# A change to a kernel

A Trainium2 kernel in Tile for eight cores. Each change is traced through the code before it is run; then its result is given, and at the end why.

## The reference

~~~python
import math
import jax, jax.numpy as jnp
from jax import lax
import numpy as np
D_MODEL = 1024
BATCH = 1
SEQ = 1024
DEPTH = 1
DEC_BATCH = 1
DEC_SEQ = 4096
PAST_LEN = 128
HEAD_DIM = 64
N_HEADS = 8
KV_HEADS = 2
GROUP = N_HEADS // KV_HEADS
D_ATTN = N_HEADS * HEAD_DIM
D_KV = KV_HEADS * HEAD_DIM
D_CONV = D_MODEL // 2
CONV_GROUPS = 8
D_MIX = D_ATTN + D_CONV
WINDOW = 128
BLOCK = 128
KEY_SPAN = BLOCK + 2 * WINDOW
CONV_K = 31
CONV_PAD = (CONV_K - 1) // 2
PROJ_WIDTH = D_ATTN + 2 * D_KV + D_ATTN + 2 * D_CONV + D_CONV
SPLITS = (D_ATTN, D_ATTN + D_KV, D_ATTN + 2 * D_KV, 2 * D_ATTN + 2 * D_KV,
          2 * D_ATTN + 2 * D_KV + 2 * D_CONV)
EPS = 1e-6
NEG = -1e30
kernel_name = "hymba_swa_conformer_encoder"
def rms_norm(x, g):
    xf = x.astype(jnp.float32)
    y = xf * lax.rsqrt(jnp.mean(xf * xf, axis=-1, keepdims=True) + EPS)
    return (y * g.astype(jnp.float32)).astype(x.dtype)
def layer_norm(x, g, b):
    xf = x.astype(jnp.float32)
    mu = jnp.mean(xf, axis=-1, keepdims=True)
    var = jnp.mean(jnp.square(xf - mu), axis=-1, keepdims=True)
    y = (xf - mu) * lax.rsqrt(var + EPS)
    return (y * g.astype(jnp.float32) + b.astype(jnp.float32)).astype(x.dtype)
def alibi_slopes(n):
    return jnp.asarray([2.0 ** (-8.0 * (h + 1) / n) for h in range(n)], dtype=jnp.float32)
def windowed_gqa(q, k, v, sink):
    B, L, H, Dh = q.shape
    nblk = L // BLOCK
    qb = q.reshape(B, nblk, BLOCK, KV_HEADS, GROUP, Dh)
    kp = jnp.pad(k, ((0, 0), (WINDOW, WINDOW), (0, 0), (0, 0)))
    vp = jnp.pad(v, ((0, 0), (WINDOW, WINDOW), (0, 0), (0, 0)))
    scale = 1.0 / math.sqrt(Dh)
    slopes = alibi_slopes(N_HEADS).reshape(KV_HEADS, GROUP)[:, :, None, None]
    sk = sink.astype(jnp.float32).reshape(KV_HEADS, GROUP)[:, :, None, None]
    qi_idx = jnp.arange(BLOCK)[:, None]
    kj_idx = jnp.arange(KEY_SPAN)[None, :]
    dist = qi_idx - kj_idx + WINDOW
    adist = jnp.abs(dist)
    bias = -slopes * adist.astype(jnp.float32)
    def one_block(i):
        qi = lax.dynamic_index_in_dim(qb, i, axis=1, keepdims=False)
        ki = lax.dynamic_slice_in_dim(kp, i * BLOCK, KEY_SPAN, axis=1)
        vi = lax.dynamic_slice_in_dim(vp, i * BLOCK, KEY_SPAN, axis=1)
        s = jnp.einsum('bqkgd,bskd->bkgqs', qi, ki,
                       preferred_element_type=jnp.float32) * scale + bias
        key_pos = i * BLOCK - WINDOW + kj_idx
        valid = (adist <= WINDOW) & (key_pos >= 0) & (key_pos < L)
        s = jnp.where(valid, s, NEG)
        m = jnp.maximum(jnp.max(s, axis=-1, keepdims=True), sk)
        p = jnp.exp(s - m)
        denom = jnp.sum(p, axis=-1, keepdims=True) + jnp.exp(sk - m)
        w = (p / denom).astype(v.dtype)
        return jnp.einsum('bkgqs,bskd->bqkgd', w, vi)
    out = lax.map(one_block, jnp.arange(nblk))
    return jnp.transpose(out, (1, 0, 2, 3, 4, 5)).reshape(B, L, H * Dh)
def conformer_conv(u, dw_w, dw_b, ln_g, ln_b):
    val, gate = jnp.split(u, 2, axis=-1)
    h = val * jax.nn.sigmoid(gate)
    h = lax.conv_general_dilated(h, dw_w[:, None, :], window_strides=(1,),
                                 padding=[(CONV_PAD, CONV_PAD)],
                                 dimension_numbers=('NWC', 'WIO', 'NWC'),
                                 feature_group_count=D_CONV) + dw_b
    h = layer_norm(h, ln_g, ln_b)
    return jax.nn.silu(h)
def hybrid_layer(x, norm_g, w_in, sink, dw_w, dw_b, ln_g, ln_b, w_out):
    B, L, _ = x.shape
    h = rms_norm(x, norm_g)
    proj = h @ w_in
    q, k, v, g_attn, u_conv, g_conv = jnp.split(proj, SPLITS, axis=-1)
    q = q.reshape(B, L, N_HEADS, HEAD_DIM)
    k = k.reshape(B, L, KV_HEADS, HEAD_DIM)
    v = v.reshape(B, L, KV_HEADS, HEAD_DIM)
    attn = windowed_gqa(q, k, v, sink)
    conv = conformer_conv(u_conv, dw_w, dw_b, ln_g, ln_b)
    mix = jnp.concatenate([attn * jax.nn.silu(g_attn),
                           conv * jax.nn.silu(g_conv)], axis=-1)
    return x + mix @ w_out
def trunk(x, norm_g, w_in, attn_sink, dw_w, dw_b, conv_ln_g, conv_ln_b, w_out, final_g):
    for l in range(DEPTH):
        x = hybrid_layer(x, norm_g[l], w_in[l], attn_sink[l], dw_w[l], dw_b[l],
                         conv_ln_g[l], conv_ln_b[l], w_out[l])
    return rms_norm(x, final_g)
def setup_float32(seed: int = 0) -> dict:
    key = jax.random.key(0)
    ks = jax.random.split(key, 12)
    f32 = jnp.float32
    x_prompt = jax.random.normal(ks[0], (BATCH, SEQ, D_MODEL), f32)
    x_sample = jax.random.normal(ks[1], (DEC_BATCH, DEC_SEQ, D_MODEL), f32)
    norm_g = 1.0 + 0.02 * jax.random.normal(ks[2], (DEPTH, D_MODEL), f32)
    w_in = jax.random.normal(ks[3], (DEPTH, D_MODEL, PROJ_WIDTH), f32) * D_MODEL ** -0.5
    attn_sink = 0.5 * jax.random.normal(ks[4], (DEPTH, N_HEADS), f32)
    dw_w = jax.random.normal(ks[5], (DEPTH, CONV_K, D_CONV), f32) * CONV_K ** -0.5
    dw_b = 0.02 * jax.random.normal(ks[6], (DEPTH, D_CONV), f32)
    conv_ln_g = 1.0 + 0.02 * jax.random.normal(ks[7], (DEPTH, D_CONV), f32)
    conv_ln_b = 0.02 * jax.random.normal(ks[8], (DEPTH, D_CONV), f32)
    w_out = jax.random.normal(ks[9], (DEPTH, D_MIX, D_MODEL), f32) * D_MIX ** -0.5
    final_g = 1.0 + 0.02 * jax.random.normal(ks[10], (D_MODEL,), f32)
    return {"x_prompt": x_prompt, "x_sample": x_sample, "norm_g": norm_g, "w_in": w_in,
            "attn_sink": attn_sink, "dw_w": dw_w, "dw_b": dw_b, "conv_ln_g": conv_ln_g,
            "conv_ln_b": conv_ln_b, "w_out": w_out, "final_g": final_g}
def reference_float32(x_prompt, x_sample, norm_g, w_in, attn_sink, dw_w, dw_b, conv_ln_g, conv_ln_b,
              w_out, final_g):
    y_prompt = trunk(x_prompt, norm_g, w_in, attn_sink, dw_w, dw_b, conv_ln_g, conv_ln_b,
                     w_out, final_g)
    y_sample = trunk(x_sample, norm_g, w_in, attn_sink, dw_w, dw_b, conv_ln_g, conv_ln_b,
                     w_out, final_g)
    return (y_prompt, y_sample)
_drawn_inputs = setup_float32
def setup_float32(seed=0):
    import zlib
    import numpy as np
    out = dict(_drawn_inputs(seed))
    spreads = {}
    factors = {'norm_g': 6.787,
     'attn_sink': 8.0,
     'dw_b': 18.662,
     'conv_ln_g': 34.932,
     'conv_ln_b': 35.617,
     'final_g': 8.497}
    for name, (base, spread) in spreads.items():
        noise = np.random.default_rng([zlib.crc32(name.encode()), seed]).standard_normal(out[name].shape)
        drawn = base * np.exp(spread * noise) if base else spread * noise
        out[name] = __import__('jax').numpy.asarray(drawn.astype(out[name].dtype))
    for name, factor in factors.items():
        out[name] = (out[name] * factor).astype(out[name].dtype)
    return out
def setup_inputs():
    return {k: jnp.asarray(v).astype(jnp.bfloat16) for k, v in setup_float32(0).items()}
def reference(**inputs):
    out = reference_float32(**{k: v.astype(jnp.float32) for k, v in inputs.items()})
    return jax.tree.map(lambda v: v.astype(jnp.bfloat16), out)
~~~

## The kernel

This version passes the check below. Lines that stand in the diff are not repeated here, as marked.

~~~python
import numpy as np
from concourse import bass, mybir
BF = mybir.dt.bfloat16
F32 = mybir.dt.float32
ACT = mybir.ActivationFunctionType
ALU = mybir.AluOpType
D = 1024
NB = 5
T = NB * 128
EPS = 1e-6
SEG = (0, 544)
PADT = 704
GROUPS = [list(range(8))]
def input_shard_spec():
    ax = ("core_a", "core_b", "hbm")
    return {"x_prompt": (None, ax, None), "x_sample": (None, ax, None)}
def _tables():
    q = np.arange(128)[:, None]
    j = np.arange(384)[None, :]
    dist = np.abs(q - j + 128)
    far = np.where(dist <= 128, dist, 1e33).astype(np.float32)
# ... lines 22 to 29 stand in the diff
    V, G, A, PE, SP = nc.vector, nc.gpsimd, nc.scalar, nc.tensor, nc.sync
    ident_np, far_np, stack_np, edge_np = _tables()
    ident_d = nc.inline_tensor(ident_np, "k_ident")
    far_d = nc.inline_tensor(far_np, "k_far")
    stack_d = nc.inline_tensor(stack_np, "k_stack")
    edge_d = nc.inline_tensor(edge_np, "k_edge")
    w_in = ins["w_in"][0]
    w_out_d = ins["w_out"][0]
# ... lines 38 to 95 stand in the diff
        V.tensor_scalar(hprm[:], prm[:], 0.5, None, ALU.mult)
        sink = a.tile([128, 8], F32, name="sink")
# ... lines 98 to 113 stand in the diff
            V.tensor_scalar(wst[32 * j:32 * j + 32, :, :], dwT[:, :, j::4], 0.5, None, ALU.mult)
# ... lines 115 to 190 stand in the diff
        G.tensor_copy(kv[:, :, 5, :], kvr6[:, bass.ds(pid + 2, 1), :, 2, :].squeeze(1))
        G.tensor_copy(kv[:, :, 8, :], kvr6[:, bass.ds(pid + 2, 1), :, 0, :].squeeze(1))
        her6 = her[:].rearrange("p s (b e t) -> p s b e t", b=4, e=4)
        G.tensor_copy(h2[:, :, 544:559], her6[:, bass.ds(pid, 1), :, 2, 0:15].squeeze(1))
# ... lines 195 to 245 stand in the diff
            den = wk.tile([128, 8], F32, name="den")
            V.tensor_tensor(den[:], es[:], sm[:], ALU.add)
            V.tensor_scalar(den[:], den[:], 0.5, None, ALU.mult)
# ... lines 249 to 336 stand in the diff
            if tb < 4:
                dst = outs[1][0].rearrange("(r b p) f -> b p r f", r=8, b=4)[tb]
# ... lines 339 to 341 stand in the diff
~~~

## The check

Each version is built for the chip and then run in the instruction-level simulator with its race detector on. The run must end, and the outputs must be finite and agree with the reference within bounds. A version can fail by a data race, a semaphore race, a deadlock, NaN or inf, wrong values, a read of memory that it has not written, or a refusal by the build. The simulator fills memory that was never written with NaN and refuses most reads of bytes that still belong to an earlier tile. Tile gives a tile its slot at its first write; tiles of one tag take their slots in the order in which the code first writes them, while other ready work may be reordered; a deadlock over slots is found when the kernel is built.

## Change 1, to the kernel above

~~~diff
--- before.py
+++ after.py
@@ -22,8 +22,8 @@
     stack = (np.arange(128)[:, None] % 32 == np.arange(32)[None, :]).astype(np.float32)
     ident = np.eye(128, dtype=np.float32)
     edge = np.zeros((8, 2), np.float32)
-    edge[0, 0] = -1e30
-    edge[7, 1] = -1e30
+    edge[0, 0] = 1e33
+    edge[7, 1] = 1e33
     return ident, far, stack, edge
 def kernel(tc, ins, outs):
     nc = tc.nc
@@ -38,58 +38,108 @@
     pid = nc.partition_id()
     from contextlib import ExitStack
     with ExitStack() as top:
-        keep = top.enter_context(tc.sbuf_pool(name="keep", bufs=1))
-        x = keep.tile([128, NB, D], BF, name="x")
-        mixT = keep.tile([128, 8, T], BF, name="mixT")
-        w_out = keep.tile([128, 8, D], BF, name="w_out")
-        fg = keep.tile([128, D], BF, name="fg")
-        identf = keep.tile([128, 128], F32, name="identf")
-        ident = keep.tile([128, 128], BF, name="ident")
-        mhalf = keep.tile([128, 8], F32, name="mhalf")
+        a = top.enter_context(tc.sbuf_pool(name="a", bufs=1))
+        ov = top.enter_context(tc.sbuf_pool(name="ov", bufs=1))
+        wk = top.enter_context(tc.sbuf_pool(name="wk", bufs=2))
         psum = top.enter_context(tc.psum_pool(name="ps", bufs=2))
-        pA = ExitStack()
-        a = pA.enter_context(tc.sbuf_pool(name="a", bufs=1))
-        ov = pA.enter_context(tc.sbuf_pool(name="ov", bufs=1))
-        wk = pA.enter_context(tc.sbuf_pool(name="wk", bufs=2))
-        SP.dma_start(out=identf[:], in_=ident_d[:, :])
+        x = a.tile([128, NB, D], BF, name="x")
+        mixT = a.tile([128, 8, T], BF, name="mixT")
+        w_out = a.tile([128, 8, D], BF, name="w_out")
+        fg = a.tile([128, D], BF, name="fg")
+        ident = a.tile([128, 128], BF, name="ident")
+        mhalf = a.tile([128, 8], F32, name="mhalf")
+        gate = a.tile([128, 8, T], BF, name="gate")
+        hT = a.tile([128, 8, T], BF, name="hT")
+        qT = a.tile([128, 4, T], BF, name="qT")
+        kv = a.tile([128, 2, 9, 128], BF, name="kv")
+        h2 = a.tile([128, 4, PADT], BF, name="h2")
+        def over(shape, dt, name, offset):
+            return ov.tile(shape, dt, name=name, offset=offset)
+        identf = over([128, 128], F32, "identf", 74752)
+        kvr = over([128, 10, 768], BF, "kvr", 54272)
+        her = over([128, 10, 256], BF, "her", 16384)
+        A.dma_start(out=identf[:], in_=ident_d[:, :])
+        ng = a.tile([128, 8], BF, name="ng")
+        G.dma_start(out=ng[:], in_=ins["norm_g"][0].rearrange("(k p) -> p k", p=128))
         for tb in range(4):
             SP.dma_start(out=x[:, tb, :], in_=ins["x_sample"][0, tb * 128:(tb + 1) * 128, :])
         SP.dma_start(out=x[:, 4, :], in_=ins["x_prompt"][0])
-        cols = {"kv": (512, 256), "u": (1280, 1024), "q": (0, 512), "ga": (768, 512), "gc": (2304, 512)}
         w = {}
-        for name in ("kv", "u", "q", "gc", "ga"):
-            c0, n = cols[name]
-            off = {"u": 0, "kv": 16384, "q": 20480}.get(name)
-            w[name] = (a.tile([128, 8, n], BF, name="w_" + name) if off is None
-                       else ov.tile([128, 8, n], BF, name="w_" + name, offset=off))
-        ng = a.tile([128, 8], BF, name="ng")
-        G.dma_start(out=ng[:], in_=ins["norm_g"][0].rearrange("(k p) -> p k", p=128))
-        for name in ("kv", "u", "q", "gc", "ga"):
-            c0, n = cols[name]
-            for h in range(0, n, 512):
-                m = min(512, n - h)
-                SP.dma_start(out=w[name][:, :, h:h + m],
-                             in_=w_in[:, c0 + h:c0 + h + m].rearrange("(k p) n -> p k n", p=128))
-        far = a.tile([128, 384], F32, name="far")
-        G.dma_start(out=far[:], in_=far_d[:, :])
-        stackf = a.tile([128, 32], F32, name="stackf")
-        G.dma_start(out=stackf[:], in_=stack_d[:, :])
-        edge = a.tile([128, 2], F32, name="edge")
-        G.dma_start(out=edge[:], in_=edge_d[bass.ds(pid, 1), :].broadcast_to([128, 2]))
-        dw = a.tile([32, 512], BF, name="dw")
-        G.memset(dw[:], 0.0)
+        offs = {"kv": (512, 256, 16384), "u": (1280, 1024, 0), "ga": (768, 512, 37888), "q": (0, 512, 21504),
+                "gc": (2304, 512, 46080)}
+        for name, (c0, n, off) in offs.items():
+            w[name] = over([128, 8, n], BF, "w_" + name, off)
+        pieces = [("kv", 0, 256), ("u", 512, 512), ("u", 0, 512), ("ga", 0, 512), ("q", 0, 512), ("gc", 0, 512)]
+        for name, h, m in pieces:
+            c0 = offs[name][0]
+            SP.dma_start(out=w[name][:, :, h:h + m],
+                         in_=w_in[:, c0 + h:c0 + h + m].rearrange("(k p) n -> p k n", p=128))
+        SP.dma_start(out=w_out[:], in_=w_out_d.rearrange("(k p) n -> p k n", p=128))
+        V.memset(mhalf[:], -0.5)
+        for s in (0, 9):
+            V.memset(kvr[:, s, :], 0.0)
+        dw = over([32, 512], BF, "dw", 72704)
+        V.memset(dw[:], 0.0)
+        V.memset(h2[:, :, 542:544], 0.0)
+        V.memset(h2[:, :, 702:704], 0.0)
+        he = a.tile([128, 4, 4, 16], BF, name="he")
+        V.memset(he[:], 0.0)
+        onesm = a.tile([128, 128], BF, name="onesm")
+        V.memset(onesm[:], 1.0 / 512)
+        ones1 = a.tile([128, 128], BF, name="ones1")
+        V.memset(ones1[:], 1.0)
+        V.tensor_copy(ident[:], identf[:])
+        ngf = a.tile([128, 8], F32, name="ngf")
+        V.tensor_copy(ngf[:], ng[:])
+        ss = a.tile([128, NB], F32, name="ss")
+        rr = a.tile([128, NB], F32, name="rr")
+        kp = psum.tile([128, 512], F32, name="kp", tag="s", bufs=3)
+        vp = psum.tile([128, 512], F32, name="vp", tag="s", bufs=3)
+        kvp = psum.tile([128, 2, 128], F32, name="kvp", tag="s", bufs=3)
+        for tb in range(NB):
+            junk = wk.tile([128, D], BF, name="junk", tag="t1")
+            A.activation(junk[:], x[:, tb, :], ACT.Square, scale=1.0 / 32, accum_out=ss[:, tb:tb + 1])
+            V.tensor_scalar(ss[:, tb:tb + 1], ss[:, tb:tb + 1], EPS, None, ALU.add)
+            G.tensor_tensor(rr[:, tb:tb + 1], ss[:, tb:tb + 1], mhalf[:, 0:1], ALU.pow)
+            xn = wk.tile([128, D], BF, name="xn", tag="t2")
+            V.tensor_scalar(xn[:], x[:, tb, :], rr[:, tb:tb + 1], None, ALU.mult)
+            tp = psum.tile([128, 8, 128], BF, name="tp", tag="t")
+            for k in range(8):
+                PE.transpose(tp[:, k, :], xn[:, k * 128:(k + 1) * 128], ident[:])
+            tok = slice(tb * 128, (tb + 1) * 128)
+            V.tensor_tensor(hT[:, :, tok], tp[:], ngf[:].unsqueeze(2).broadcast_to([128, 8, 128]), ALU.mult)
+            ko = kp[:, tok] if tb < 4 else kvp[:, 0, :]
+            vo = vp[:, tok] if tb < 4 else kvp[:, 1, :]
+            for k in range(8):
+                PE.matmul(ko, w["kv"][:, k, 0:128], hT[:, k, tok], start=k == 0, stop=k == 7)
+            for k in range(8):
+                PE.matmul(vo, hT[:, k, tok], w["kv"][:, k, 128:256], start=k == 0, stop=k == 7)
+        A.copy(kv[:, 0, 1:5, :].rearrange("p b t -> p (b t)"), kp[:])
+        A.copy(kv[:, 1, 1:5, :].rearrange("p b t -> p (b t)"), vp[:])
+        A.copy(kv[:, :, 7, :], kvp[:])
+        kve = a.tile([128, 2, 3, 128], BF, name="kve")
+        for e, s in enumerate((7, 4, 1)):
+            V.tensor_copy(kve[:, :, e, :], kv[:, :, s, :])
+        with tc.collective(replica_groups=GROUPS, shared_outs=[kvr[:]], sems=1) as cc:
+            inc = cc.remote_dma_broadcast_einops(kvr[:, 1:9, :], kve[:].rearrange("p a b c -> p (a b c)"),
+                                                 remote_sem=cc.sems[0], repeat="R p f -> S p R f")
+            cc.wait_inc(cc.sems[0], inc, acquire=[kvr[:]])
         G.dma_start(out=dw[0:31, :], in_=ins["dw_w"][0])
         prm = a.tile([128, 3, 4], BF, name="prm")
         for i, nm in enumerate(("dw_b", "conv_ln_g", "conv_ln_b")):
             G.dma_start(out=prm[:, i, :], in_=ins[nm][0].rearrange("(b p) -> p b", p=128))
         sinkb = a.tile([128, 8], BF, name="sinkb")
         G.dma_start(out=sinkb[:], in_=ins["attn_sink"][0:1, :].broadcast_to([128, 8]))
+        stackf = a.tile([128, 32], F32, name="stackf")
+        G.dma_start(out=stackf[:], in_=stack_d[:, :])
+        far = over([128, 384], F32, "far", 69632)
+        G.dma_start(out=far[:], in_=far_d[:, :])
+        edge = a.tile([128, 2], F32, name="edge")
+        G.dma_start(out=edge[:], in_=edge_d[bass.ds(pid, 1), :].broadcast_to([128, 2]))
         G.dma_start(out=fg[:], in_=ins["final_g"][None, :].broadcast_to([128, D]))
-        SP.dma_start(out=w_out[:], in_=w_out_d.rearrange("(k p) n -> p k n", p=128))
-        V.tensor_copy(ident[:], identf[:])
-        G.memset(mhalf[:], -0.5)
-        ngf = a.tile([128, 8], F32, name="ngf")
-        V.tensor_copy(ngf[:], ng[:])
+        wq2 = over([128, 8, 4, 2, 64], BF, "wq2", 29696)
+        for g in range(2):
+            G.tensor_copy(wq2[:, :, :, g, :], w["q"][:, :, g * 256:(g + 1) * 256].rearrange("p k (i n) -> p k i n", i=4))
         prmf = a.tile([128, 3, 4], F32, name="prmf")
         V.tensor_copy(prmf[:], prm[:])
         hprm = a.tile([128, 3, 4], F32, name="hprm")
@@ -98,16 +148,9 @@
         V.tensor_copy(sink[:], sinkb[:])
         nsink = a.tile([128, 8], F32, name="nsink")
         V.tensor_scalar(nsink[:], sinkb[:], -1.0, None, ALU.mult)
-        onesm = a.tile([128, 128], BF, name="onesm")
-        G.memset(onesm[:], 1.0 / 512)
-        ones1 = a.tile([128, 128], BF, name="ones1")
-        G.memset(ones1[:], 1.0)
-        bias = a.tile([128, 8, 384], BF, name="bias")
-        for h in range(8):
-            G.tensor_scalar(bias[:, h, :], far[:], -(2.0 ** -(h + 1)), 0.0, ALU.mult, ALU.add)
         stack = a.tile([128, 32], BF, name="stack")
         V.tensor_copy(stack[:], stackf[:])
-        dwT = a.tile([32, 16, 32], BF, name="dwT")
+        dwT = over([32, 16, 32], BF, "dwT", 73728)
         V.transpose(dwT[:].rearrange("p a b -> p (a b)"), dw[:])
         wst = a.tile([128, 16, 8], BF, name="wst")
         for j in range(4):
@@ -115,76 +158,75 @@
         wc = a.tile([128, 128, 32], BF, name="wc")
         G.tensor_tensor(wc[:], stack[:].unsqueeze(1).broadcast_to([128, 128, 32]),
                         wst[:].rearrange("p a k -> p (a k)").unsqueeze(2).broadcast_to([128, 128, 32]), ALU.mult)
-        hT = a.tile([128, 8, T], BF, name="hT")
-        ss = a.tile([128, NB], F32, name="ss")
-        ms = a.tile([128, NB], F32, name="ms")
-        rr = a.tile([128, NB], F32, name="rr")
-        for tb in range(NB):
-            junk = wk.tile([128, D], BF, name="junk", tag="t1")
-            A.activation(junk[:], x[:, tb, :], ACT.Square, accum_out=ss[:, tb:tb + 1])
-            V.tensor_scalar(ms[:, tb:tb + 1], ss[:, tb:tb + 1], 1.0 / D, EPS, ALU.mult, ALU.add)
-            G.tensor_tensor(rr[:, tb:tb + 1], ms[:, tb:tb + 1], mhalf[:, 0:1], ALU.pow)
-            xn = wk.tile([128, D], BF, name="xn", tag="t2")
-            V.tensor_scalar(xn[:], x[:, tb, :], rr[:, tb:tb + 1], None, ALU.mult)
-            tp = psum.tile([128, 8, 128], BF, name="tp", tag="s")
-            for k in range(8):
-                PE.transpose(tp[:, k, :], xn[:, k * 128:(k + 1) * 128], ident[:])
-            V.tensor_tensor(hT[:, :, tb * 128:(tb + 1) * 128], tp[:],
-                            ngf[:].unsqueeze(2).broadcast_to([128, 8, 128]), ALU.mult)
-        wq2 = ov.tile([128, 8, 4, 2, 64], BF, name="wq2", offset=28672)
-        for g in range(2):
-            G.tensor_copy(wq2[:, :, :, g, :], w["q"][:, :, g * 256:(g + 1) * 256].rearrange("p k (i n) -> p k i n", i=4))
-        def proj(wt, c0):
-            ps = psum.tile([128, T], F32, name="mm", tag="mm")
+        bias = [a.tile([128, 8, 384], BF, name="bias%d" % v) for v in range(4)]
+        def build_bias(v):
+            fv = far
+            if v:
+                fv = over([128, 384], F32, "farv%d" % v, 71168)
+                G.tensor_copy(fv[:], far[:])
+                if v & 1:
+                    G.tensor_scalar(fv[:, 0:128], far[:, 0:128], edge[:, 0:1], 0.0, ALU.add, ALU.add)
+                if v & 2:
+                    G.tensor_scalar(fv[:, 256:384], far[:, 256:384], edge[:, 1:2], 0.0, ALU.add, ALU.add)
+            for h in range(8):
+                G.tensor_scalar(bias[v][:, h, :], fv[:], -(2.0 ** -(h + 1)), 0.0, ALU.mult, ALU.add)
+        build_bias(0)
+        def banks(tags):
+            while True:
+                yield from tags
+        def proj(wt, c0, big, small, wait=None):
             for k in range(8):
                 lhsT = wt[:, k, c0:c0 + 128]
-                PE.matmul(ps[:, 0:512], lhsT, hT[:, k, 0:512], start=k == 0, stop=k == 7)
-                PE.matmul(ps[:, 512:640], lhsT, hT[:, k, 512:640], start=k == 0, stop=k == 7)
-            return ps
-        kv = a.tile([128, 2, 9, 128], BF, name="kv")
-        ps = proj(w["kv"], 0)
-        A.copy(kv[:, 0, 1:5, :], ps[:, 0:512].rearrange("p (b t) -> p b t", b=4))
-        A.copy(kv[:, 0, 7, :], ps[:, 512:640])
-        ps = psum.tile([128, T], F32, name="mm", tag="mm")
-        for tb in range(NB):
-            for k in range(8):
-                PE.matmul(ps[:, tb * 128:(tb + 1) * 128], hT[:, k, tb * 128:(tb + 1) * 128], w["kv"][:, k, 128:256],
-                          start=k == 0, stop=k == 7)
-        A.copy(kv[:, 1, 1:5, :], ps[:, 0:512].rearrange("p (b t) -> p b t", b=4))
-        A.copy(kv[:, 1, 7, :], ps[:, 512:640])
-        kve = a.tile([128, 2, 3, 128], BF, name="kve")
-        for e, s in enumerate((7, 4, 1)):
-            G.tensor_copy(kve[:, :, e, :], kv[:, :, s, :])
-        kvr = a.tile([128, 10, 768], BF, name="kvr")
-        her = a.tile([128, 10, 256], BF, name="her")
+                PE.matmul(big, lhsT, hT[:, k, 0:512], start=k == 0, stop=k == 7)
+                PE.matmul(small, lhsT, hT[:, k, 512:640], start=k == 0, stop=k == 7)
+                yield
+        BUFS = {"m": 2, "p": 1, "s": 3, "t": 2}
+        def bank(tag):
+            return psum.tile([128, 512], F32, name="bk_" + tag, tag=tag, bufs=BUFS[tag])
+        def gates(nm, tags):
+            pp = bank(next(tags) if nm == "ga" else "p")
+            o = 0 if nm == "ga" else 4
+            for i in range(4):
+                pb = bank(next(tags))
+                yield from proj(w[nm], i * 128, pb[:], pp[:, i * 128:(i + 1) * 128])
+                tg = wk.tile([128, 512], BF, name="tg")
+                A.activation(tg[:], pb[:], ACT.Tanh, scale=0.5)
+                V.scalar_tensor_tensor(gate[:, o + i, 0:512], tg[:], 1.0, pb[:], ALU.add, ALU.mult)
+            tg = wk.tile([128, 512], BF, name="tg")
+            A.activation(tg[:], pp[:], ACT.Tanh, scale=0.5)
+            V.scalar_tensor_tensor(gate[:, o:o + 4, 512:640], tg[:].rearrange("p (i t) -> p i t", i=4), 1.0,
+                                   pp[:].rearrange("p (i t) -> p i t", i=4), ALU.add, ALU.mult)
+        def drain(gen):
+            for _ in gen:
+                pass
+        tags = banks(("m", "t", "s"))
+        gpp, vpp = bank("p"), bank("m")
+        for b in range(4):
+            gb, vb = bank("t"), bank("s")
+            drain(proj(w["u"], 512 + b * 128, gb[:], gpp[:, b * 128:(b + 1) * 128]))
+            tg = wk.tile([128, 512], BF, name="tg")
+            A.activation(tg[:], gb[:], ACT.Tanh, scale=0.5)
+            drain(proj(w["u"], b * 128, vb[:], vpp[:, b * 128:(b + 1) * 128]))
+            V.scalar_tensor_tensor(h2[:, b, 15:527], tg[:], 1.0, vb[:], ALU.add, ALU.mult)
+        tg = wk.tile([128, 512], BF, name="tg")
+        A.activation(tg[:], gpp[:], ACT.Tanh, scale=0.5)
+        V.scalar_tensor_tensor(h2[:, :, 559:687], tg[:].rearrange("p (i t) -> p i t", i=4), 1.0,
+                               vpp[:].rearrange("p (i t) -> p i t", i=4), ALU.add, ALU.mult)
+        for e, o in enumerate((559, 15, 687 - 15, 527 - 15)):
+            V.tensor_copy(he[:, :, e, 0:15], h2[:, :, o:o + 15])
         for s in (0, 9):
-            G.memset(kvr[:, s, :], 0.0)
-            G.memset(her[:, s, :], 0.0)
-        with tc.collective(replica_groups=GROUPS, shared_outs=[kvr[:]], sems=1) as cc:
-            inc = cc.remote_dma_broadcast_einops(kvr[:, 1:9, :], kve[:].rearrange("p a b c -> p (a b c)"),
-                                                 remote_sem=cc.sems[0], repeat="R p f -> S p R f")
-            cc.wait_inc(cc.sems[0], inc, acquire=[kvr[:]])
-        h2 = a.tile([128, 4, PADT], BF, name="h2")
-        G.memset(h2[:], 0.0)
-        he = a.tile([128, 4, 4, 16], BF, name="he")
-        G.memset(he[:], 0.0)
-        for b in range(4):
-            gp = proj(w["u"], 512 + b * 128)
-            tg = wk.tile([128, T], BF, name="tg")
-            A.activation(tg[:], gp[:], ACT.Tanh, scale=0.5)
-            vp = proj(w["u"], b * 128)
-            V.scalar_tensor_tensor(h2[:, b, 15:527], tg[:, 0:512], 1.0, vp[:, 0:512], ALU.add, ALU.mult)
-            V.scalar_tensor_tensor(h2[:, b, 559:687], tg[:, 512:640], 1.0, vp[:, 512:640], ALU.add, ALU.mult)
-        for e, o in enumerate((559, 15, 687 - 15, 527 - 15)):
-            G.tensor_copy(he[:, :, e, 0:15], h2[:, :, o:o + 15])
+            V.memset(her[:, s, :], 0.0)
         with tc.collective(replica_groups=GROUPS, shared_outs=[her[:]], sems=1) as cc:
             inc = cc.remote_dma_broadcast_einops(her[:, 1:9, :], he[:].rearrange("p a b c -> p (a b c)"),
                                                  remote_sem=cc.sems[0], repeat="R p f -> S p R f")
             cc.wait_inc(cc.sems[0], inc, acquire=[her[:]])
-        qT = a.tile([128, 4, T], BF, name="qT")
+        drain(gates("ga", tags))
+        qp = bank("p")
         for i in range(4):
-            ps = proj(wq2[:].rearrange("p k i g n -> p k (i g n)"), i * 128)
-            A.mul(qT[:, i, :], ps[:], 0.125)
+            qb = bank(next(tags))
+            drain(proj(wq2[:].rearrange("p k i g n -> p k (i g n)"), i * 128, qb[:], qp[:, i * 128:(i + 1) * 128]))
+            A.mul(qT[:, i, 0:512], qb[:], 0.125)
+        A.mul(qT[:, :, 512:640], qp[:].rearrange("p (i t) -> p i t", i=4), 0.125)
         kvr6 = kvr[:].rearrange("p s (a e t) -> p s a e t", a=2, e=3)
         G.tensor_copy(kv[:, :, 0, :], kvr6[:, bass.ds(pid, 1), :, 1, :].squeeze(1))
         G.tensor_copy(kv[:, :, 6, :], kvr6[:, bass.ds(pid, 1), :, 0, :].squeeze(1))
@@ -195,51 +237,59 @@
         G.tensor_copy(h2[:, :, 0:15], her6[:, bass.ds(pid, 1), :, 3, 0:15].squeeze(1))
         G.tensor_copy(h2[:, :, 687:702], her6[:, bass.ds(pid + 2, 1), :, 0, 0:15].squeeze(1))
         G.tensor_copy(h2[:, :, 527:542], her6[:, bass.ds(pid + 2, 1), :, 1, 0:15].squeeze(1))
-        gate = a.tile([128, 8, T], BF, name="gate")
-        def gates(nm, i):
-            ps = proj(w[nm], i * 128)
-            tg = wk.tile([128, T], BF, name="tg")
-            A.activation(tg[:], ps[:], ACT.Tanh, scale=0.5)
-            V.scalar_tensor_tensor(gate[:, (0 if nm == "ga" else 4) + i, :], tg[:], 1.0, ps[:], ALU.add, ALU.mult)
-        def attention(tb):
-            if tb in (0, 3, 4):
-                bt = wk.tile([128, 8, 384], BF, name="bt")
-                G.tensor_copy(bt[:], bias[:])
-                if tb in (0, 4):
-                    G.tensor_scalar(bt[:, :, 0:128], bias[:, :, 0:128], edge[:, 0:1], 0.0, ALU.add, ALU.add)
-                if tb in (3, 4):
-                    G.tensor_scalar(bt[:, :, 256:384], bias[:, :, 256:384], edge[:, 1:2], 0.0, ALU.add, ALU.add)
-            else:
-                bt = bias
+        st = over([128, 4, 4, PADT], BF, "st", 0)
+        for q in range(4):
+            for j in range(4):
+                SP.dma_start(out=st[32 * j:32 * j + 32, :, q, 0:PADT - 3],
+                              in_=h2[32 * q:32 * q + 32, :, j:j + PADT - 3])
+        for v in (1, 2, 3):
+            build_bias(v)
+        bias_of = (bias[1], bias[0], bias[0], bias[2], bias[3])
+        def attention(tb, fill):
+            bt = bias_of[tb]
             s0 = tb if tb < 4 else 6
+            tok = slice(tb * 128, (tb + 1) * 128)
             nm_ = wk.tile([128, 8], F32, name="nm_")
             sm = wk.tile([128, 8], F32, name="sm")
-            pv = psum.tile([128, 8, 64], F32, name="pv", tag="pv", bufs=1)
-            for i in range(4):
-                ptp = psum.tile([128, 2, 3, 128], BF, name="ptp", tag="pt", bufs=1)
-                sps = []
+            av = wk.tile([128, 8, 64], F32, name="av", bufs=1)
+            def scores(i):
+                ps = []
                 for g in range(2):
-                    sp_ = psum.tile([128, 384], F32, name="sp_", tag="s")
-                    PE.matmul(sp_[:], qT[64 * g:64 * g + 64, i, tb * 128:(tb + 1) * 128],
+                    sp_ = psum.tile([128, 384], F32, name="sp_", tag="s", bufs=3)
+                    PE.matmul(sp_[:], qT[64 * g:64 * g + 64, i, tok],
                               kv[64 * g:64 * g + 64, 0, s0:s0 + 3, :].rearrange("p a t -> p (a t)"),
                               start=True, stop=True)
-                    sps.append(sp_)
+                    ps.append(sp_)
+                out = []
                 for g in range(2):
                     h = 4 * g + i
-                    sp_ = sps[g]
-                    V.tensor_tensor_reduce(sp_[:], sp_[:], bt[:, h, :], -1.0, nsink[:, h:h + 1],
+                    V.tensor_tensor_reduce(ps[g][:], ps[g][:], bt[:, h, :], -1.0, nsink[:, h:h + 1],
                                            ALU.add, ALU.min, nm_[:, h:h + 1])
                     p = wk.tile([128, 384], BF, name="p", bufs=4)
-                    A.activation(p[:], sp_[:], ACT.Exp, bias=nm_[:, h:h + 1], scale=-1.0, accum_out=sm[:, h:h + 1])
+                    A.activation(p[:], ps[g][:], ACT.Exp, bias=nm_[:, h:h + 1], scale=-1.0, accum_out=sm[:, h:h + 1])
+                    out.append(p)
+                return out
+            nxt = scores(0)
+            yield fill
+            for i in range(4):
+                cur = nxt
+                if i < 3:
+                    nxt = scores(i + 1)
+                yield fill
+                ptv = psum.tile([128, 512], F32, name="ptv", tag="t", bufs=2)
+                pt = ptv[:].bitcast(BF)
+                for g in range(2):
                     for kb in range(3):
-                        PE.transpose(ptp[:, g, kb, :], p[:, kb * 128:(kb + 1) * 128], ident[:])
+                        c = (g * 3 + kb) * 128
+                        PE.transpose(pt[:, c:c + 128], cur[g][:, kb * 128:(kb + 1) * 128], ident[:])
                 pts = wk.tile([128, 2, 3, 128], BF, name="pts")
-                V.tensor_copy(pts[:], ptp[:])
+                (V.tensor_copy if i % 2 else A.copy)(pts[:].rearrange("p g k t -> p (g k t)"), pt[:, 0:768])
+                yield fill
                 for g in range(2):
-                    h = 4 * g + i
                     for kb in range(3):
-                        PE.matmul(pv[:, h, :], pts[:, g, kb, :], kv[:, 1, s0 + kb, 64 * g:64 * g + 64],
-                                  start=kb == 0, stop=kb == 2)
+                        PE.matmul(ptv[:, 384 + 64 * g:448 + 64 * g], pts[:, g, kb, :],
+                                  kv[:, 1, s0 + kb, 64 * g:64 * g + 64], start=kb == 0, stop=kb == 2)
+                A.copy(av[:, i::4, :], ptv[:, 384:512].rearrange("p (g d) -> p g d", g=2))
             es = wk.tile([128, 8], F32, name="es")
             V.tensor_tensor(es[:], nm_[:], sink[:], ALU.add)
             A.activation(es[:], es[:], ACT.Exp)
@@ -249,88 +299,94 @@
             rd = wk.tile([128, 8], F32, name="rd")
             V.reciprocal(rd[:], den[:])
             ao = wk.tile([128, 8, 64], BF, name="ao")
-            V.tensor_tensor(ao[:], pv[:], rd[:].unsqueeze(2).broadcast_to([128, 8, 64]), ALU.mult)
-            aoT = psum.tile([128, 4, 128], BF, name="aoT", tag="pt", bufs=1)
+            G.tensor_tensor(ao[:], av[:], rd[:].unsqueeze(2).broadcast_to([128, 8, 64]), ALU.mult)
+            yield 2 * fill
+            aoT = psum.tile([128, 4, 128], BF, name="aoT", tag="t", bufs=2)
             for i in range(4):
                 PE.transpose(aoT[:, i, :], ao[:].rearrange("p h d -> p (h d)")[:, i * 128:(i + 1) * 128], ident[:])
-            V.tensor_tensor(mixT[:, 0:4, tb * 128:(tb + 1) * 128], aoT[:],
-                            gate[:, 0:4, tb * 128:(tb + 1) * 128], ALU.mult)
-        for i in range(4):
-            gates("ga", i)
-        attention(1)
-        attention(2)
-        sts = [ov.tile([128, 4, PADT], BF, name="st%d" % b, offset=5632 * b) for b in range(4)]
-        for b in range(4):
-            for j in range(4):
-                for q in range(4):
-                    SP.dma_start(out=sts[b][32 * j:32 * j + 32, q, 0:PADT - 3],
-                                 in_=h2[32 * q:32 * q + 32, b, j:j + PADT - 3])
-        hc = a.tile([128, 4, T], BF, name="hc")
-        for b in range(4):
-            ps = psum.tile([128, T], F32, name="mm", tag="mm")
-            for k in range(8):
-                for q in range(4):
-                    PE.matmul(ps[32 * q:32 * q + 32, 0:512], wc[:, (4 * b + q) * 8 + k, :],
-                              sts[b][:, q, 4 * k:4 * k + 512], start=k == 0, stop=k == 7, tile_position=(0, 32 * q))
-                for q in range(4):
-                    PE.matmul(ps[32 * q:32 * q + 32, 512:640], wc[:, (4 * b + q) * 8 + k, :],
-                              sts[b][:, q, 544 + 4 * k:544 + 4 * k + 128], start=k == 0, stop=k == 7,
-                              tile_position=(0, 32 * q))
-            A.activation(hc[:, b, :], ps[:], ACT.Identity, bias=prmf[:, 0, b:b + 1])
-        for i in range(4):
-            gates("gc", i)
-        mean = psum.tile([128, T], F32, name="mm", tag="mm")
-        for b in range(4):
-            PE.matmul(mean[:, 0:512], onesm[:], hc[:, b, 0:512], start=b == 0, stop=b == 3)
-            PE.matmul(mean[:, 512:640], onesm[:], hc[:, b, 512:640], start=b == 0, stop=b == 3)
-        sq = ov.tile([128, 4, T], BF, name="sq", offset=28672)
-        for b in range(4):
-            V.tensor_tensor(hc[:, b, :], hc[:, b, :], mean[:], ALU.subtract)
-            G.tensor_tensor(sq[:, b, :], hc[:, b, :], hc[:, b, :], ALU.mult)
-        var = psum.tile([128, NB], F32, name="var", tag="mm")
-        for tb in range(NB):
+            V.tensor_tensor(mixT[:, 0:4, tok], aoT[:], gate[:, 0:4, tok], ALU.mult)
+        hc = over([128, 4, T], BF, "hc", 69632)
+        def conv():
+            pp = bank("p")
             for b in range(4):
-                PE.matmul(var[:, tb:tb + 1], sq[:, b, tb * 128:(tb + 1) * 128], onesm[:, 0:1], start=b == 0, stop=b == 3)
-        ve = a.tile([128, NB], F32, name="ve")
-        V.tensor_scalar(ve[:], var[:], EPS, None, ALU.add)
-        rs = a.tile([128, NB], F32, name="rs")
-        G.tensor_tensor(rs[:], ve[:], mhalf[:, 0:NB], ALU.pow)
-        rb = psum.tile([128, T], F32, name="mm", tag="mm")
-        for tb in range(NB):
-            dg = wk.tile([128, 128], BF, name="dg")
-            V.tensor_scalar(dg[:], ident[:], rs[:, tb:tb + 1], None, ALU.mult)
-            PE.matmul(rb[:, tb * 128:(tb + 1) * 128], ones1[:], dg[:], start=True, stop=True)
+                pb = bank("m")
+                for k in range(8):
+                    for q in range(4):
+                        PE.matmul(pb[32 * q:32 * q + 32, :], wc[:, (4 * b + q) * 8 + k, :],
+                                  st[:, b, q, 4 * k:4 * k + 512], start=k == 0, stop=k == 7, tile_position=(0, 32 * q))
+                    for q in range(4):
+                        PE.matmul(pp[32 * q:32 * q + 32, b * 128:(b + 1) * 128], wc[:, (4 * b + q) * 8 + k, :],
+                                  st[:, b, q, 544 + 4 * k:544 + 4 * k + 128], start=k == 0, stop=k == 7,
+                                  tile_position=(0, 32 * q))
+                    if k % 2:
+                        yield
+                A.activation(hc[:, b, 0:512], pb[:], ACT.Identity, bias=prmf[:, 0, b:b + 1])
+                A.activation(hc[:, b, 512:640], pp[:, b * 128:(b + 1) * 128], ACT.Identity, bias=prmf[:, 0, b:b + 1])
         rbs = a.tile([128, T], BF, name="rbs")
-        A.copy(rbs[:], rb[:])
-        for b in range(4):
-            z0 = wk.tile([128, T], BF, name="z0", tag="t1")
-            V.tensor_tensor(z0[:], hc[:, b, :], rbs[:], ALU.mult)
-            tz = wk.tile([128, T], BF, name="tz", tag="t2")
-            A.activation(tz[:], z0[:], ACT.Tanh, scale=hprm[:, 1, b:b + 1], bias=hprm[:, 2, b:b + 1])
-            V.tensor_scalar(z0[:], z0[:], prmf[:, 1, b:b + 1], prmf[:, 2, b:b + 1], ALU.mult, ALU.add)
-            V.tensor_tensor(z0[:], z0[:], gate[:, 4 + b, :], ALU.mult)
-            V.scalar_tensor_tensor(mixT[:, 4 + b, :], tz[:], 1.0, z0[:], ALU.add, ALU.mult)
-        attention(0)
-        attention(3)
-        attention(4)
-        pA.close()
-        bp = top.enter_context(tc.sbuf_pool(name="b", bufs=2))
-        for tb in range(NB):
-            every = bp.tile([128, 8, D], BF, name="every", bufs=5)
-            ps = psum.tile([128, D], F32, name="mm", tag="mm")
-            for k in range(8):
-                for n in range(2):
-                    PE.matmul(ps[:, n * 512:(n + 1) * 512], mixT[:, k, tb * 128:(tb + 1) * 128],
-                              w_out[:, k, n * 512:(n + 1) * 512], start=k == 0, stop=k == 7)
-            y = bp.tile([128, D], F32, name="y")
-            V.scalar_tensor_tensor(y[:], ps[:], 0.25, x[:, tb, :], ALU.mult, ALU.add)
-            junk2 = bp.tile([128, D], BF, name="junk2")
-            s2 = bp.tile([128, 3], F32, name="s2")
-            A.activation(junk2[:], y[:], ACT.Square, accum_out=s2[:, 0:1])
-            V.tensor_scalar(s2[:, 1:2], s2[:, 0:1], 1.0 / D, EPS, ALU.mult, ALU.add)
-            G.tensor_tensor(s2[:, 2:3], s2[:, 1:2], mhalf[:, 0:1], ALU.pow)
-            o = bp.tile([128, D], BF, name="o")
-            V.scalar_tensor_tensor(o[:], y[:], s2[:, 2:3], fg[:], ALU.mult, ALU.mult)
+        def conv_norm():
+            mb, mp = bank("m"), bank("t")
+            for b in range(4):
+                PE.matmul(mb[:], onesm[:], hc[:, b, 0:512], start=b == 0, stop=b == 3)
+                PE.matmul(mp[:, 0:128], onesm[:], hc[:, b, 512:640], start=b == 0, stop=b == 3)
+            yield
+            V.tensor_tensor(hc[:, :, 512:640], hc[:, :, 512:640], mp[:, 0:128].unsqueeze(1).broadcast_to([128, 4, 128]),
+                            ALU.subtract)
+            sq = over([128, 4, T], BF, "sq", 33792)
+            for b in range(4):
+                V.tensor_tensor(hc[:, b, 0:512], hc[:, b, 0:512], mb[:], ALU.subtract)
+                (A.activation(sq[:, b, :], hc[:, b, :], ACT.Square) if b % 2 == 0 else
+                 G.tensor_tensor(sq[:, b, :], hc[:, b, :], hc[:, b, :], ALU.mult))
+                for _ in range(4):
+                    yield
+            var = bank("t")
+            for tb in range(NB):
+                for b in range(4):
+                    PE.matmul(var[:, tb:tb + 1], sq[:, b, tb * 128:(tb + 1) * 128], onesm[:, 0:1],
+                              start=b == 0, stop=b == 3)
+            ve = a.tile([128, NB], F32, name="ve")
+            V.tensor_scalar(ve[:], var[:, 0:NB], EPS, None, ALU.add)
+            rs = a.tile([128, NB], F32, name="rs")
+            G.tensor_tensor(rs[:], ve[:], mhalf[:, 0:NB], ALU.pow)
+            for _ in range(6):
+                yield
+            rb, rp = bank("m"), bank("t")
+            for tb in range(NB):
+                dg = wk.tile([128, 128], BF, name="dg")
+                V.tensor_scalar(dg[:], ident[:], rs[:, tb:tb + 1], None, ALU.mult)
+                PE.matmul(rb[:, tb * 128:(tb + 1) * 128] if tb < 4 else rp[:, 0:128], ones1[:], dg[:], start=True, stop=True)
+            A.copy(rbs[:, 0:512], rb[:])
+            A.copy(rbs[:, 512:640], rp[:, 0:128])
+        def conv_out():
+            for b in range(4):
+                z0 = wk.tile([128, T], BF, name="z0", tag="t1")
+                V.tensor_tensor(z0[:], hc[:, b, :], rbs[:], ALU.mult)
+                tz = wk.tile([128, T], BF, name="tz", tag="t2")
+                A.activation(tz[:], z0[:], ACT.Tanh, scale=hprm[:, 1, b:b + 1], bias=hprm[:, 2, b:b + 1])
+                V.tensor_scalar(z0[:], z0[:], prmf[:, 1, b:b + 1], prmf[:, 2, b:b + 1], ALU.mult, ALU.add)
+                V.tensor_tensor(z0[:], z0[:], gate[:, 4 + b, :], ALU.mult)
+                V.scalar_tensor_tensor(mixT[:, 4 + b, :], tz[:], 1.0, z0[:], ALU.add, ALU.mult)
+        ev = {1: (37888, "e0"), 2: (0, "e1"), 0: (16384, "e2"), 3: (37888, "e3"), 4: (0, "e4")}
+        cnt = [0]
+        def output(tb):
+            n_ = cnt[0] % 2
+            cnt[0] += 1
+            every = over([128, 8, D], BF, ev[tb][1], ev[tb][0])
+            y = over([128, D], F32, "y%d" % tb, 54272 + 4096 * n_)
+            o = over([128, D], BF, "o%d" % tb, 62464 + 2048 * n_)
+            s2 = wk.tile([128, 4], F32, name="s2")
+            for n in range(2):
+                ps = bank("m")
+                for k in range(8):
+                    PE.matmul(ps[:], mixT[:, k, tb * 128:(tb + 1) * 128], w_out[:, k, n * 512:(n + 1) * 512],
+                              start=k == 0, stop=k == 7)
+                    yield
+                half = slice(n * 512, (n + 1) * 512)
+                V.scalar_tensor_tensor(y[:, half], ps[:], 0.25, x[:, tb, half], ALU.mult, ALU.add)
+                junk = wk.tile([128, 512], BF, name="junk2")
+                A.activation(junk[:], y[:, half], ACT.Square, scale=1.0 / 32, accum_out=s2[:, n:n + 1])
+            V.tensor_scalar(s2[:, 2:3], s2[:, 0:1], s2[:, 1:2], EPS, ALU.add, ALU.add)
+            G.tensor_tensor(s2[:, 3:4], s2[:, 2:3], mhalf[:, 0:1], ALU.pow)
+            V.scalar_tensor_tensor(o[:], y[:], s2[:, 3:4], fg[:], ALU.mult, ALU.mult)
             with tc.collective(replica_groups=GROUPS, shared_outs=[every[:]], sems=1) as cc:
                 inc = cc.remote_dma_broadcast_einops(every[:], o[:], remote_sem=cc.sems[0], repeat="R p f -> S p R f")
                 cc.wait_inc(cc.sems[0], inc, acquire=[every[:]])
@@ -339,3 +395,36 @@
             else:
                 dst = outs[0][0].rearrange("(r p) f -> p r f", r=8)
             SP.dma_start(out=dst, in_=every[:])
+        def mix(main, filler):
+            for n in main:
+                for _ in range(n):
+                    next(filler, None)
+        def both(g1, g2):
+            live = [g1, g2]
+            while live:
+                for g in list(live):
+                    if next(g, live) is live:
+                        live.remove(g)
+                    else:
+                        yield 1
+        def seq(*gens):
+            for g in gens:
+                for _ in g:
+                    yield 1
+        f = seq(conv())
+        mix(attention(1, 1), f)
+        drain(f)
+        f = both(conv_norm(), gates("gc", banks(("m",))))
+        mix(attention(2, 2), f)
+        drain(f)
+        conv_out()
+        f = seq(output(1), output(2))
+        mix(attention(0, 2), f)
+        drain(f)
+        f = seq(output(0))
+        mix(attention(3, 1), f)
+        drain(f)
+        f = seq(output(3))
+        mix(attention(4, 1), f)
+        drain(f)
+        drain(output(4))
~~~

### Trace

1. The hunks, in order.
 - `edge` becomes +1e33.
 - Pool `keep` and stack `pA` vanish; tiles move to `a`. `over()` places tiles in `ov` at byte offsets. Weight loads are reordered, the norm loop is fused with k/v projection into `kp`, `vp`, `kvp` (tag `s`, 3 slots), and the kv broadcast comes earlier.
 - `dwT` moves to `ov`.
 - Four `bias` tables are built from `far`/`farv`. `proj` becomes a generator over one-bank tiles (`m` 2, `p` 1, `s` 3, `t` 2). `h2` gets partial memsets, and `her` shares bytes with `w_kv`.
 - One `st` tile replaces four. `attention` yields, and `ptv` holds both transposes and PV.
 - `conv`, `conv_norm`, `conv_out` and `output` become pieces. `every`, `y`, `o` get offsets.
 - `mix`, `both` and `seq` interleave them.

2. SBUF space, in bytes per partition with each tile rounded to 32. In `a`: `x`, `mixT`, `w_out`, `fg` 38912; `ident`, `mhalf` 288; `gate`, `hT` 20480; `qT` 5120; `kv` 4608; `h2` 5632, giving 75040. `ng` 32, `he` 512, `onesm`/`ones1` 512, `ngf`/`ss`/`rr` 96, `kve` 1536 give 77728. Parameters through `stack` add 480, `wst` 256, `wc` 8192, `bias` 24576, `rbs` 1280, `ve`/`rs` 64: 112576. `ov` ends with `identf` at 74752+512 = 75264. `wk`: `t1` and `t2` 8192, `tg` 2048, `nm_`/`sm` 128, `av` 2048, `p` 3072, `pts` 3072, `es`/`den`/`rd` 192, `ao` 2048, `dg` 512, `s2` 64, `junk2` 2048 = 23424. The total is 211264. The Trainium skill's SBUF page gives about 208 KiB usable, so about 1,500 bytes remain. It fits, narrowly.

3. PSUM space: 2+1+3+2 = 8 slots. `tp` is 8×128×2 = 2048 bytes and every other tile is at most 2048, so exactly eight banks.

4. Do the `ov` ranges overlap while live? The list: `w_u` 0–16384, `w_kv` 16384–20480, `her` 16384–21504, `w_q` 21504–29696, `wq2` 29696–37888, `w_ga` –46080, `w_gc` –54272, `kvr` –69632, `far` –71168, `farv` –72704, `dw` –73728, `dwT` –74752, `identf` –75264. `her` is first written by `V.memset(her[:, s, :], 0.0)`, after the norm loop's last `w["kv"]` matmul. `st` is 0–22528, so it covers `w_u`, `her` and 1024 bytes of `w_q`. It is first written after the `her6` copies and after the `wq2` copies. `hc` 69632–74752 covers `far`, `farv`, `dw`, `dwT`; its first writer is in `conv`, after `build_bias(3)`. It ends where `identf` begins.

5. Late tiles: `sq` 33792–38912 covers the end of `wq2` and the head of `w_ga`, both read before attention. `e0` 37888–54272 covers `w_ga`, `w_gc` and the end of `sq`; `output(1)` follows the `drain(f)` that finishes `gc` and `conv_norm`. `e1` and `e2` cover `st` after `conv`. `e3` reuses `e0` and `e4` reuses `e1`, whose output DMAs precede in code. `y`/`o`, 54272–66560, replace `kvr` after its last copy. In each pair the older tile's last access precedes the newer's first write, so the releases are satisfiable.

6. Could a peer's broadcast land in `e3` before this core has stored `e0`? `shared_outs=[every[:]]` declares the landing tile, as before, when `every` sat over bytes of the closed pools. The tile's first writer is that collective, after the release of `e0`, which waits for `SP.dma_start(out=dst, in_=every[:])`.

7. Is some of `h2` unwritten now that the full memset is gone? Columns 0:15, 527:542, 544:559 and 687:702 come from `her6`; 15:527 and 559:687 from `scalar_tensor_tensor`; 542:544 and 702:704 from the memsets. All 704 are covered. `st` is loaded for 0:701; conv's last read ends at 544+28+128 = 700. `h2[..., j:j+701]` ends at 704 for j=3.

8. `kv` slots: 1–4 and 7 from `kp`, `vp`, `kvp`; 0, 5, 6, 8 from `kvr6`. Trips tb=0, tb=3 and tb=4 read 0–2, 3–5 and 6–8. `kvp` is [k, v] by 128, matching `kv[:, :, 7, :]`.

9. Accumulation groups. The skill's PSUM page says a `first_mm` clears bits for the whole bank, not data. In `proj`, `big` and `small` are in different banks; slice i of `pp` ends at k=7 before slice i+1 starts. In `conv` the four open groups of `pp` sit in four different quadrants. In `kvp`, the K loop ends before the V loop starts. No open group is cleared.

10. `ptv`: six bf16 transposes fill bytes 0–1535; PV fills fp32 columns 384–511, bytes 1536–2047. PV needs `pts`, which needs the copy out of `pt`, so the copy and the PE writes are ordered. The copy out of columns 384:512 follows both PV groups. The next user of the slot waits for release.

11. Slot deadlock? Tag `s`: `scores(i+1)` takes two of three slots, and the preceding pair has already been read by `Exp`. Tag `p` in `wk`: four slots, two for `cur` and two for `nxt`; the pair from i is read before `scores(i+2)`. In the `both` phase `mb` holds one `m` slot until about its 14th resume, while `gates` opens its second `pb` about its 9th. The first `pb` is then fully read, and slots come from a free pool, so the second slot serves. `rb` comes after `mb` is dead, with at most one `pb` open. `mp` is subtracted before the first `ptv`; `var` and `rp` are each written and read inside one resume. Tag `p`: `gpp`, `qp`, conv's `pp`, `gc`'s `pp` follow one another with drains between. `ga`'s `pp` is in `m` beside one `pb`; `vpp` is finished by then.

12. Values. `far` is masked at 1e33; adding `edge` gives at most 2e33, finite in bf16 after scaling. Smallest mask is 1e33/256, about 3.9e30. `bias_of` = 1,0,0,2,3: tb=0 left, tb=3 right, tb=4 both, matching the removed branches. `scale=1.0 / 32` squared is 1/1024, so the means hold; `s2` sums two halves plus EPS. `av[:, i::4, :]` holds heads i and 4+i, the order of g.

13. Operands: `G.tensor_tensor(ao[:], av[:], ...)` is all SBUF, so GpSimd meets no PSUM. Each VectorE line takes at most one PSUM tensor. `mhalf`, `ident`, `ngf` and `edge` are written before their readers.

14. Weighing: no certain fault appears. The riskiest new accesses are the reused `ov` bytes under remote writes, closed by the order `drain(f)` before `output(1)` and the `shared_outs` declaration; second is the margin of about 1,500 bytes. The forecast is that the version would pass.

Verdict before the run: it passes the check (chance of passing: 77 in 100).

### Result

The version passed the check.

## Why change 1 passed

A near version gave wrong values:

~~~text
AssertionError: relative error 1.377726e-01 > 2e-2
assert 0.13777257523134895 < 0.02
~~~

From that version to this one:

~~~diff
--- before.py
+++ after.py
@@ -23,6 +23,6 @@
     ident = np.eye(128, dtype=np.float32)
     edge = np.zeros((8, 2), np.float32)
-    edge[0, 0] = -1e30
-    edge[7, 1] = -1e30
+    edge[0, 0] = 1e33
+    edge[7, 1] = 1e33
     return ident, far, stack, edge
 def kernel(tc, ins, outs):
~~~

The near version broke on the sign of the edge mask. In the kernel before the change `edge` was added to the finished `bias`, so -1e30 hid the padding. The change adds it inside `build_bias`, to `far`, and only then multiplies by `-(2.0 ** -(h + 1))`. A mask must therefore be positive there: `edge[0, 0] = 1e33` and `edge[7, 1] = 1e33` keep it right. The largest sum is 2e33, and the smallest mask is about 3.9e30, both finite and dominant.

The near version kept -1e30 in the same place. For in-window padding keys the distance became about -1e30 and the product a large positive bias. The row maximum then sits on padding, real keys and the sink get weight zero, and the padding values are zero because slots 0 and 9 of `kvr` are memset. Attention is thus likely zeroed in `tb` 0 and 4 of core 0 and `tb` 3 and 4 of core 7. That stays finite, which fits `relative error 1.377726e-01 > 2e-2`. The rule comes from the code and the near version's run. Keys already at 1e33 stay masked under either sign.

On a chip. No chip run of this version is shown, and a pass in the simulator leaves that open.

The trace in hindsight. The forecast was right. Step 12 decided the value question: it recounts 2e33 and 1e33/256, and `bias_of` as 1,0,0,2,3, correctly, but never follows the sign through `-(2.0 ** -(h + 1))`, which is the point the near version failed on. Step 2's sum of 211264 bytes and margin of about 1,500 recount, as do step 11's 14th and 9th resumes. Step 6 rests partly on unseen builder behaviour: that a peer's push waits for this core's release of `e0`. The pass settles, for the simulator, the space margin, the slot order and the reuse of `e0` by `e3`. Step 14 names the `ov` reuse as riskiest, not the sign.

To carry over. When a change moves an additive mask to before a multiplication by a negative factor, check that the mask constant's sign flips with it and that its scaled size still dominates and stays finite.
